# A change to a kernel

A Trainium2 kernel in raw Bass. Each change is traced through the code before it is run; then its result is given, and at the end why.

## The inputs

From the reference program:

~~~python
D_MODEL = 1024
BATCH = 1
SEQ = 256
DEPTH = 2
N_A = DEPTH // 2
N_B = DEPTH - N_A
N_DENSE = (DEPTH + 1) // 2
N_MOE = DEPTH // 2
MEM_LEN = 256
HEAD_DIM = 64
MEM_HEADS = 4
MEM_DIM = MEM_HEADS * HEAD_DIM
MIX_DIM = D_MODEL - MEM_DIM
GLA_HEADS = 4
GLA_DV = MIX_DIM // GLA_HEADS
GLA_DK = GLA_DV // 2
GLA_KDIM = GLA_HEADS * GLA_DK
GLA_GATE_RANK = 16
GLA_GATE_NORM = 16.0
GLA_CHUNK = 64
DIFF_HEADS = MIX_DIM // (2 * HEAD_DIM)
DIFF_VDIM = 2 * HEAD_DIM
Q_BLOCK = 128
ROPE_THETA = 10000.0
FFN_DENSE = 2816
N_EXPERTS = 8
TOP_K = 2
FFN_EXPERT = 3584
MOE_BLOCK = 256
EPS = 1e-6
A_SPLITS = (GLA_KDIM, 2 * GLA_KDIM, 2 * GLA_KDIM + MIX_DIM, 2 * GLA_KDIM + 2 * MIX_DIM,
            2 * GLA_KDIM + 2 * MIX_DIM + GLA_GATE_RANK)
W_IN_A = 2 * GLA_KDIM + 2 * MIX_DIM + GLA_GATE_RANK + MEM_DIM
W_IN_B = MIX_DIM + MEM_DIM
kernel_name = "yoco_gla_diffattn_moe_memory"
_drawn_inputs = setup_inputs
def setup_inputs(seed: int = 0) -> dict:
    key = jax.random.key(seed)
    ks = list(jax.random.split(key, 32))
    it = iter(ks)
    def normal(shape, scale):
        return jax.random.normal(next(it), shape, jnp.float32) * scale
    def w(shape, fan_in):
        return normal(shape, fan_in ** -0.5)
    def gain(shape):
        return 1.0 + normal(shape, 0.02)
    return {
        "x": normal((BATCH, SEQ, D_MODEL), 1.0),
        "mem": normal((BATCH, MEM_LEN, D_MODEL), 1.0),
        "g_mix": gain((DEPTH, D_MODEL)),
        "g_ffn": gain((DEPTH, D_MODEL)),
        "w_mem_kv": w((DEPTH, D_MODEL, 2 * MEM_DIM), D_MODEL),
        "w_out": w((DEPTH, D_MODEL, D_MODEL), D_MODEL),
        "w_in_a": w((N_A, D_MODEL, W_IN_A), D_MODEL),
        "w_gk_up": w((N_A, GLA_GATE_RANK, GLA_KDIM), GLA_GATE_RANK),
        "b_gk": normal((N_A, GLA_KDIM), 0.01),
        "g_gla": gain((N_A, GLA_DV)),
        "g_kv": gain((D_MODEL,)),
        "w_kv": w((D_MODEL, 2 * MIX_DIM), D_MODEL),
        "w_in_b": w((N_B, D_MODEL, W_IN_B), D_MODEL),
        "lambda_q1": normal((N_B, HEAD_DIM), 0.1),
        "lambda_k1": normal((N_B, HEAD_DIM), 0.1),
        "lambda_q2": normal((N_B, HEAD_DIM), 0.1),
        "lambda_k2": normal((N_B, HEAD_DIM), 0.1),
        "g_subln": gain((N_B, DIFF_VDIM)),
        "w_dense_gate": w((N_DENSE, D_MODEL, FFN_DENSE), D_MODEL),
        "w_dense_up": w((N_DENSE, D_MODEL, FFN_DENSE), D_MODEL),
        "w_dense_down": w((N_DENSE, FFN_DENSE, D_MODEL), FFN_DENSE),
        "w_router": w((N_MOE, D_MODEL, N_EXPERTS), D_MODEL),
        "w_exp_gate": w((N_MOE, N_EXPERTS, D_MODEL, FFN_EXPERT), D_MODEL),
        "w_exp_up": w((N_MOE, N_EXPERTS, D_MODEL, FFN_EXPERT), D_MODEL),
        "w_exp_down": w((N_MOE, N_EXPERTS, FFN_EXPERT, D_MODEL), FFN_EXPERT),
        "g_final": gain((D_MODEL,)),
    }
def setup_inputs(seed=0):
    import zlib
    import numpy as np
    out = dict(_drawn_inputs(seed))
    spreads = {}
    factors = {'b_gk': 8.0, 'g_kv': 3.203, 'g_subln': 2.723, 'g_final': 2.809}
    for name, (base, spread) in spreads.items():
        noise = np.random.default_rng([zlib.crc32(name.encode()), seed]).standard_normal(out[name].shape)
        drawn = base * np.exp(spread * noise) if base else spread * noise
        out[name] = __import__('jax').numpy.asarray(drawn.astype(out[name].dtype))
    for name, factor in factors.items():
        out[name] = (out[name] * factor).astype(out[name].dtype)
    return out
~~~

## The kernel

This version passes the check below. Parts that the changes do not touch are left out, as marked.

~~~python
import math
from contextlib import ExitStack
import concourse.bass as bass
from concourse import mybir
F32 = mybir.dt.float32
F32R = mybir.dt.float32r
U32 = mybir.dt.uint32
I32 = mybir.dt.int32
ALU = mybir.AluOpType
ACT = mybir.ActivationFunctionType
AX = mybir.AxisListType
P = 128
D = 1024
S = 256
KT = D // P
TT = S // P
# ... lines 17 to 22 left out
F_DENSE, F_EXP, NE = 2816, 3584, 8
# ... lines 24 to 30 left out
C_ID, C_IOTA, C_STRICT, C_CAUSAL, C_GLA, C_ROPE, C_EPS = 0, 128, 384, 512, 640, 704, 832
C_N = 833
def prefill_slots(w):
    slots, first = [], {}
    def add(stage, src, k0, kt, n0, n):
        first.setdefault(stage, len(slots))
        slots.append((src, k0, kt, n0, n))
# ... lines 38 to 44 left out
    for base in (768, 1536):
        add("in_a", w["w_in_a"][0], 0, 4, base, 512)
        add("in_a", w["w_in_a"][0], 4, 4, base, 512)
        add("in_a", w["w_in_a"][0], 0, 8, base + 512, 256)
# ... lines 49 to 53 left out
    n = F_DENSE // 256
    for i in range(n + 1):
        if i < n:
            add("dense", w["w_dense_gate"][0], 0, 8, 256 * i, 256)
            add("dense", w["w_dense_up"][0], 0, 8, 256 * i, 256)
        if i > 0:
            add("dense", w["w_dense_down"][0], 2 * (i - 1), 2, 0, D)
    blocks("in_b", w["w_in_b"][0], 2)
    blocks("kv", w["w_kv"], 3)
    for pair in (3, 0, 1, 2):
        add("out_b", w["w_out"][1], 2 * pair, 2, 0, D)
    add("router", w["w_router"][0], 0, 8, 0, NE)
    first["experts"] = len(slots)
    return slots, first
W_QMEM = 2 * GH * GDK + 2 * MIX + RANK
STEPS = F_EXP // 512
PER_EXPERT = 6 * STEPS
def trunk(nc, x, mem, g_mix, g_ffn, w_mem_kv, w_out, w_in_a, w_gk_up, b_gk, g_gla, g_kv, w_kv, w_in_b,
          lambda_q1, lambda_k1, lambda_q2, lambda_k2, g_subln, w_dense_gate, w_dense_up, w_dense_down,
          w_router, w_exp_gate, w_exp_up, w_exp_down, g_final, consts, out):
    W = dict(w_mem_kv=w_mem_kv, w_out=w_out, w_in_a=w_in_a, w_kv=w_kv, w_in_b=w_in_b,
             w_dense_gate=w_dense_gate, w_dense_up=w_dense_up, w_dense_down=w_dense_down, w_router=w_router)
    slots, first = prefill_slots(W)
    NPRE = first["experts"]
    routed_rows = nc.dram_tensor("routed_rows", ((NE + 1) * P, D), F32).ap()
    normed_rows = nc.dram_tensor("normed_rows", (S, D), F32).ap()
    with ExitStack() as ctx:
        def sb(name, shape, dt=F32):
            return ctx.enter_context(nc.sbuf_tensor(name, shape, dt))
        def sem(name):
            return ctx.enter_context(nc.semaphore(name))
# ... lines 85 to 93 left out
        act_hi = sb("act_hi", [P, KT, S], F32R)
        act_lo = sb("act_lo", [P, KT, S], F32R)
# ... lines 96 to 99 left out
        SCATTER_BANKS = (3, 7, 0, 7)
        ps = ctx.enter_context(nc.psum_tensor("ps", [P, 8, 512], F32))
        sb("split_pad", [P, 184])
        with ExitStack() as prefill:
# ... lines 104 to 107 left out
            T = sbp("T", [P, 8, D])
            v_tok = sbp("v_tok", [P, TT, MIX])
            kmT = sbp("kmT", [P, 2, 2, S])
            vm = sbp("vm", [P, 2, TT, MEM_DIM])
            qmT = sbp("qmT", [P, 2, S])
# ... lines 113 to 116 left out
            f_hi = sbp("f_hi", [P, 2, 2, S], F32R)
            f_lo = sbp("f_lo", [P, 2, 2, S], F32R)
# ... lines 119 to 121 left out
        ohT = sb("ohT", [P, S], F32R)
# ... lines 123 to 125 left out
        xg_hi, xg_lo = act_hi[:, :, 0:P], act_lo[:, :, 0:P]
        h_hi, h_lo = ([buf[:, 4 * i:4 * i + 4, P:S] for i in range(2)] for buf in (act_hi, act_lo))
        ident = cst[:, C_ID:C_ID + P]
# ... lines 129 to 147 left out
        f_gate, f_h = T[:, 0, 0:512], T[:, 1, 0:512]
# ... lines 149 to 162 left out
        logT = sc[0:NE, 2, 0:S]
# ... lines 164 to 174 left out
        h_ready = sem("h_ready")
        turned = sem("turned")
        turn_hi = sem("turn_hi")
        turn_lo = sem("turn_lo")
# ... lines 179 to 181 left out
        tile0_done = sem("tile0_done")
# ... lines 183 to 191 left out
        add_done = sem("add_done")
# ... lines 193 to 207 left out
        u_score = sem("u_score")
        u_max = sem("u_max")
        u_exp = sem("u_exp")
        u_prob = sem("u_prob")
        u_turned = sem("u_turned")
        u_pT = sem("u_pT")
        u_val = sem("u_val")
        u_out = sem("u_out")
        ff_silu = sem("ff_silu")
        ff_h = sem("ff_h")
        ff_hi = sem("ff_hi")
        ff_lo = sem("ff_lo")
        lam_v = sem("lam_v")
        lam_a = sem("lam_a")
        logits_out = sem("logits_out")
        logits_turned = sem("logits_turned")
        top_d = sem("top_d")
        top_e = sem("top_e")
        chosen = sem("chosen")
        ranks = sem("ranks")
# ... lines 228 to 268 left out
        HALVES = (slice(0, 3), slice(3, 6))
        def unit_keys(u):
            kind, _, _, t = units[u]
            return S if kind == "mem" else P * (t + 1)
        def unit_scores_bank(u):
            if u < NU0:
                b = (2, 6)[u % 2]
                return ps[:, b:b + 2, 0:S]
# ... lines 277 to 281 left out
        def unit_query(u, i):
            kind, _, h, t = units[u]
            ts = slice(P * t, P * t + P)
            if u < NU0:
                return qmT[HEAD_DIM * i:HEAD_DIM * i + HEAD_DIM, h, ts]
            if kind == "mem":
                return qmT[:, h, ts] if i == 0 else qm_tok[:, t, P * h:P * h + P]
            return qT[:, h, ts] if i == 0 else q_raw[:, t, P * h:P * h + P]
        def unit_key(u, i):
            kind, l, h, _ = units[u]
            if u < NU0:
# ... lines 293 to 299 stand in the diff
                return ps[:, 2 * r, :], ps[:, 2 * r + 1, 0:256]
            return ps[:, 2 + r, :], None
        def heads_bank(part):
            two, one = ((0, 1), (2, 3))[part]
            return ps[:, two, :], ps[:, one, 0:S]
        block = ctx.enter_context(nc.Block())
        @block.sync
        def _(sp):
            with nc.allow_non_contiguous_dma(reason="the identity is a block of the constants"):
                sp.dma_start(ident, consts[:, C_ID:C_ID + P]).then_inc(ident_in, 16)
# ... lines 310 to 323 left out
            def expert_loads(sweep):
                base = NPRE + sweep * NE * PER_EXPERT
                with sp.Fori(0, NE) as e:
                    u = 0
                    for j in range(STEPS + 1):
                        for wgt in ((w_exp_gate, w_exp_up) if j < STEPS else ()):
                            for half in range(2):
                                s = base + u
# ... lines 332 to 343 left out
                        for half in (range(2) if j > 0 else ()):
                            s = base + u
# ... lines 346 to 353 left out
            over = sp.value_load(flag[0:1, 0:1], min_val=0, max_val=S)
# ... lines 355 to 364 left out
        def _(pool):
# ... lines 366 to 376 left out
            for n, used in zip(range(1, len(gains)), (2, 6, 8, 10, 12)):
# ... lines 378 to 382 left out
                pool.wait_ge(h_ready, used)
# ... lines 384 to 404 left out
        def _(act):
# ... lines 406 to 411 left out
            def split_to(end):
                for s in range(split[0], end):
                    kt, n = slot_shape(s)
                    act.wait_ge(raw_in[s % RAW], 16 * (s // RAW + 1))
                    if s >= SPLIT:
                        act.wait_ge(slot_used, s - SPLIT + 1)
                    nc.scalar.activation(w_hi[:, s % SPLIT, 0:kt * n], raw[:, s % RAW, 0:kt * n], ACT.Copy)\
                      .then_inc(hi_ready, 1)
                split[0] = max(split[0], end)
            turns = [0]
            def turn(tiles=range(TT)):
                n = turns[0]
                for t in tiles:
                    for half in range(2):
                        act.wait_ge(turned, 4 * n + 2 * t + half + 1)
                        nc.scalar.activation(
                            act_hi[:, 4 * half:4 * half + 4, P * t:P * t + P],
                            ps[:, turn_bank(n, t, half), :].rearrange("p (k n) -> p k n", k=4), ACT.Copy).then_inc(turn_hi, 1)
# ... lines 430 to 442 stand in the diff
                nc.scalar.activation(dst, src, func, scale=scale).then_inc(proj_out, 1)
            def unit_exp(u):
                nk = unit_keys(u)
                act.wait_ge(u_max, u + 1)
                for i in range(2):
                    c = 2 * (u % 3) + i
# ... lines 449 to 451 left out
            def unit_copy(u):
                n = 2 * S if units[u][0] == "mem" else unit_keys(u)
                act.wait_ge(u_turned, u + 1)
                nc.scalar.activation(pT[:, u % 2, 0:n], unit_turn_bank(u)[:, 0:n], ACT.Copy)\
                  .then_inc(u_pT, 1)
            def unit_square(u):
                kind, _, h, t = units[u]
                if kind == "diff":
                    act.wait_ge(u_out, u + 1)
                    hs = slice(DV * h, DV * h + DV)
                    nc.scalar.activation(diff_sq[:, t, hs], diff_o[:, t, hs], ACT.Square,
                                         accum_out=hss[:, DH * t + h:DH * t + h + 1]).then_inc(diff_sqs, 1)
            turn(range(0, 1))
            split_to(1)
            turn(range(1, TT))
# ... lines 467 to 469 left out
            norm(x_in, (16, 16))
# ... lines 471 to 474 left out
            turn()
            split_to(4 + 3)
            a = first["in_a"]
            act.wait_ge(one_row, 1)
            proj(a + 1, gd[0:RANK, 0:S], ps[0:RANK, 4, 0:S])
            proj(a + 2, qmT[:, :, :], ps[:, 5, :].rearrange("p (m s) -> p m s", m=2), scale=HEAD_DIM ** -0.5)
            act.wait_ge(gk_logit, 1)
            nc.scalar.activation(ge.rearrange("p (b n) -> p b n", b=2), ps[0:GDK, 6:8, :], ACT.Copy).then_inc(gk_act, 1)
# ... lines 483 to 490 left out
            def tile_out(done, n, dst, src, func=ACT.Copy):
# ... lines 492 to 534 left out
            nc.scalar.activation(hrms[:, 0:TT * GH], hss[:, 0:TT * GH], ACT.Sqrt, bias=eps, scale=1.0 / GDV)\
              .then_inc(gla_rms, 1)
            prime(ACT.Silu)
            split_to(a + 14)
            turn(range(0, 1))
            tile_out(slot_used, a + 11, H[:, 1, 0:512], ps[:, 6, :], ACT.Silu)
            tile_out(slot_used, a + 12, H[:, 1, 512:768], ps[:, 3, 0:256], ACT.Silu)
# ... lines 542 to 549 stand in the diff
            n_ff = F_DENSE // 256
            for i in range(n_ff + 1):
                base = d + 3 * i - (1 if i > 0 else 0)
                if i < n_ff:
                    split_to(base + 2)
                if i > 0:
                    act.wait_ge(ff_h, i)
                    if i > 2:
                        act.wait_ge(slot_used, base - 3)
                    nc.scalar.activation(f_hi[:, (i - 1) % 2, :, :], f_h.rearrange("p (m s) -> p m s", m=2), ACT.Copy)\
                      .then_inc(ff_hi, 1)
                if i < n_ff:
                    act.wait_ge(slot_used, base + 1)
                    nc.scalar.activation(f_gate, ps[:, i % 2, :], ACT.Silu).then_inc(ff_silu, 1)
                if i > 0:
                    split_to(base + (3 if i < n_ff else 1))
            b, k, o = first["in_b"], first["kv"], first["out_b"]
            def evacuate(n, t, last_slot, *moves, scale=1.0):
                if t == 0:
                    act.wait_ge(block0_done, n)
                else:
                    act.wait_ge(slot_used, last_slot + 1)
                for dst, src in moves:
                    ins = nc.scalar.activation(dst, src, ACT.Copy, scale=scale)
                ins.then_inc(proj_out, 1)
            def rope_evacuate(r):
                t = r % 2
                ts = slice(P * t, P * t + P)
                four, two = rope_banks(r)
                act.wait_ge(rope_turned, r + 1)
                lower, upper = slice(0, HEAD_DIM), slice(HEAD_DIM, P)
                if r < 2:
                    qm = ps[:, 2 * r + 1, 256:512]
                    nc.scalar.activation(qmT[lower, :, ts], qm[lower].rearrange("p (m n) -> p m n", m=2), ACT.Copy)
                    nc.scalar.activation(qm_tok[upper, t, :], qm[upper], ACT.Copy)
                    nc.scalar.activation(qT[lower, 0:4, ts], four[lower].rearrange("p (m n) -> p m n", m=4), ACT.Copy)
                    nc.scalar.activation(q_raw[upper, t, 0:512], four[upper], ACT.Copy)
                    nc.scalar.activation(qT[lower, 4:6, ts], two[lower].rearrange("p (m n) -> p m n", m=2), ACT.Copy)
                    nc.scalar.activation(q_raw[upper, t, 512:768], two[upper], ACT.Copy).then_inc(rope_out, 1)
                elif r < 4:
                    nc.scalar.activation(kT[:, 0:4, ts], four.rearrange("p (m n) -> p m n", m=4), ACT.Copy)\
                      .then_inc(rope_out, 1)
                else:
                    nc.scalar.activation(kT[:, 4:6, :], four.rearrange("p (m n) -> p m n", m=2), ACT.Copy)\
# ... lines 594 to 601 stand in the diff
            evacuate(1, 0, b + 1, (q_raw[:, 0, 0:512], ps[:, 4, :]), scale=q_scale)
            split_to(b + 4)
            evacuate(1, 1, b + 1, (q_raw[:, 1, 0:512], ps[:, 5, :]), scale=q_scale)
            split_to(k + 1)
            evacuate(2, 0, b + 3, (q_raw[:, 0, 512:768], ps[:, 6, 0:256]), (qm_tok[:, 0, :], ps[:, 6, 256:512]),
                     scale=q_scale)
            turn(range(0, 1))
# ... lines 609 to 611 left out
            turn(range(1, TT))
# ... lines 613 to 649 left out
            nc.scalar.activation(act_hi[:, 6:8, :], ps[:, 7, :].rearrange("p (k n) -> p k n", k=2), ACT.Copy)\
# ... lines 651 to 665 left out
            def heads_high(part):
                two, one = heads_bank(part)
                act.wait_ge(heads_turned, part + 1)
                nc.scalar.activation(act_hi[:, 3 * part:3 * part + 2, :], two.rearrange("p (h n) -> p h n", h=2), ACT.Copy)
                nc.scalar.activation(act_hi[:, 3 * part + 2, :], one, ACT.Copy).then_inc(heads_hi, 1)
# ... lines 671 to 682 left out
            norm(add_done, (10, 12))
            turn()
# ... lines 685 to 687 left out
            def gathered(sweep, e):
                for half in range(2):
                    act.wait_ge(disp, sweep * 2 * NE + 2 * e + half + 1)
                    nc.scalar.activation(xg_hi[:, 4 * half:4 * half + 4, :],
                                         ps[:, 1 + 2 * half, :].rearrange("p (k n) -> p k n", k=4), ACT.Copy)\
                      .then_inc(xg_h, 1)
            def experts(sweep):
                done = sweep * NE
                base = NPRE + done * PER_EXPERT
                def evacuate_y(i):
                    act.wait_ge(slot_used, i * PER_EXPERT + base)
                    if sweep == 0:
                        act.wait_ge(routed, 1)
                    nc.scalar.activation(y_hi[:, 0:512], ps[:, 5, :], ACT.Copy).then_inc(e_yo, 1)
                    nc.scalar.activation(y_hi[:, 512:1024], ps[:, 6, :], ACT.Copy).then_inc(e_yo, 1)
                def split_slots(e, u0, n):
                    for s in range(base + u0, base + u0 + n):
                        act.wait_ge(raw_in[s % RAW], e * (16 * PER_EXPERT // RAW) + 16 * (s // RAW + 1))
                        act.wait_ge(slot_used, e * PER_EXPERT + s - E_SPLIT + 1)
                        nc.scalar.activation(e_whi[:, (s - NPRE) % E_SPLIT, :], raw[:, s % RAW, :], ACT.Copy)\
                          .then_inc(hi_ready, 1)
                def hidden(e, j):
                    act.wait_ge(e_tr, (e + done) * STEPS + j + 1)
                    nc.scalar.activation(h_hi[j % 2], ps[:, 4, :].rearrange("p (m n) -> p m n", m=4), ACT.Copy)\
                      .then_inc(e_hi, 1)
                def expert(e, last):
                    for j in range(STEPS):
# ... lines 715 to 720 left out
                        if j == 2:
                            act.wait_ge(oh_turned, e + done + 1)
                            nc.scalar.activation(ohT[:, :], ps[:, 7, 0:256], ACT.Copy).then_inc(ohT_ready, 1)
                        act.wait_ge(slot_used, e * PER_EXPERT + base + gate_end(j))
                        nc.scalar.activation(e_h[:, :], ps[:, j % 2, :], ACT.Silu).then_inc(e_silu, 1)
                        split_slots(e, gate_end(j + 1) - 2, 2)
                    if not last:
                        split_slots(e, PER_EXPERT, 1)
                    hidden(e, STEPS - 1)
                    if not last:
# ... lines 731 to 741 left out
            over = act.value_load(flag[0:1, 0:1], min_val=0, max_val=S)
# ... lines 743 to 746 left out
            norm(e_add, (4 * (NE + 1) - 2, 4 * (NE + 1)))
        @block.vector
        def _(dve):
# ... lines 750 to 755 left out
            def split_to(end):
                for s in range(split[0], end):
                    kt, n = slot_shape(s)
                    dve.wait_ge(hi_ready, s + 1)
                    nc.vector.tensor_tensor(w_lo[:, s % SPLIT, 0:kt * n], raw[:, s % RAW, 0:kt * n],
                                            w_hi[:, s % SPLIT, 0:kt * n].bitcast(F32), ALU.subtract)\
                      .then_inc(lo_ready, 1)
                split[0] = max(split[0], end)
            turns = [0]
            def turn(tiles=range(TT)):
                n = turns[0]
                for t in tiles:
                    for half in range(2):
                        dve.wait_ge(turn_hi, 4 * n + 2 * t + half + 1)
                        ks = slice(4 * half, 4 * half + 4)
                        nc.vector.tensor_tensor(
                            act_lo[:, ks, P * t:P * t + P], ps[:, turn_bank(n, t, half), :].rearrange("p (k n) -> p k n", k=4),
# ... lines 773 to 783 stand in the diff
                        dve.wait_ge(rms_ready, TT * (streams - 1) + t + 1)
                        link(nc.vector.reciprocal(rs[:, t:t + 1], rms[:, t:t + 1]))
                    nc.vector.scalar_tensor_tensor(out=H[:, t, :], in0=xres[:, t, :], scalar=rs[:, t:t + 1],
                                                   in1=gain[:, :], op0=ALU.mult, op1=ALU.mult).then_inc(signal, 1)
                norms[0] += 1
            def residual(t, half, bank):
                xs = xres[:, t, 512 * half:512 * half + 512]
                nc.vector.tensor_tensor(xs, xs, ps[:, bank, :], ALU.add).then_inc(add_done, 1)
# ... lines 792 to 824 left out
            nc.vector.memset(gd[0:2 * RANK, 0:S], 1.0).then_inc(one_row, 1)
# ... lines 826 to 828 left out
            turn(range(0, 1))
            split_to(1)
            turn(range(1, TT))
            split_to(2)
            norm(h_ready, 1)
            split_to(4 + 2)
            turn()
            split_to(4 + 3)
            a = first["in_a"]
# ... lines 838 to 885 left out
            def gla_scores(h):
# ... lines 887 to 889 left out
                for t in range(TT):
                    for c in range(2):
                        r = slice(CHUNK * c, CHUNK * c + CHUNK)
# ... lines 893 to 912 left out
            def gla_outputs(t):
# ... lines 914 to 918 left out
                ins.then_inc(h_ready, 1)
# ... lines 920 to 936 left out
            turn(range(0, 1))
# ... lines 938 to 940 left out
            turn(range(1, TT))
            split_to(first["dense"])
            dve.wait_ge(a_tile0, 4)
            residual(0, 0, 6)
            dve.wait_ge(slot_used, first["dense"] - 2)
            residual(1, 0, 7)
            split_to(first["dense"] + 1)
            def out_a_sums(t):
                if t == 0:
                    dve.wait_ge(tile0_done, 1)
# ... lines 951 to 958 stand in the diff
            for i in range(n_ff + 1):
                base = d + 3 * i - (1 if i > 0 else 0)
                if i < n_ff:
                    split_to(base + 2)
                if i > 0:
                    dve.wait_ge(ff_hi, i)
                    nc.vector.tensor_tensor(f_lo[:, (i - 1) % 2, :, :], f_h.rearrange("p (m s) -> p m s", m=2),
                                            f_hi[:, (i - 1) % 2, :, :].bitcast(F32), ALU.subtract).then_inc(ff_lo, 1)
                    split_to(base + (3 if i < n_ff else 1))
                if i < n_ff:
                    dve.wait_ge(ff_silu, i + 1)
                    dve.wait_ge(slot_used, base + 2)
                    if i > 0:
                        dve.wait_ge(ff_lo, i)
                    nc.vector.tensor_tensor(f_h, f_gate, ps[:, 2 + i % 2, :], ALU.mult).then_inc(ff_h, 1)
            b, k, o = first["in_b"], first["kv"], first["out_b"]
            split_to(b + 2)
            def dense_sums(t):
                if t == 0:
                    dve.wait_ge(tile0_done, 2)
                else:
# ... lines 980 to 987 stand in the diff
            split_to(k + 1)
            def rope(src, r, evacuated):
                dve.wait_ge(proj_out, evacuated)
                t = r % 2
                tiles, h0, h1 = ((slice(t, t + 1), 0, DH) if r < 2 else (slice(t, t + 1), 0, 4) if r < 4
                                 else (slice(0, TT), 4, DH))
                nt, nh = tiles.stop - tiles.start, 2 * (h1 - h0)
                v = src[:, tiles, P * h0:P * h1].rearrange("p t (h c d) -> p t h c d", h=nh, c=2)
# ... lines 996 to 1008 left out
            turn(range(0, 1))
            rope(q_raw, 0, N_IN_A + 3)
            split_to(k + 2)
            turn(range(1, TT))
# ... lines 1013 to 1044 left out
            for i in range(D0 + 3, U + 1):
# ... lines 1046 to 1049 left out
                if i == D0 + 4:
                    dve.wait_ge(mem_hi, 1)
                    nc.vector.tensor_tensor(act_lo[:, 6:8, :], ps[:, 7, :].rearrange("p (k n) -> p k n", k=2),
                                            act_hi[:, 6:8, :].bitcast(F32), ALU.subtract).then_inc(mem_lo, 1)
# ... lines 1054 to 1067 left out
            def heads_low(part):
                two, one = heads_bank(part)
                dve.wait_ge(heads_hi, part + 1)
                nc.vector.tensor_tensor(act_lo[:, 3 * part:3 * part + 2, :], two.rearrange("p (h n) -> p h n", h=2),
                                        act_hi[:, 3 * part:3 * part + 2, :].bitcast(F32), ALU.subtract)
                nc.vector.tensor_tensor(act_lo[:, 3 * part + 2, :], one, act_hi[:, 3 * part + 2, :].bitcast(F32),
# ... lines 1074 to 1082 left out
            def out_b_sums(t):
                if t == 0:
                    dve.wait_ge(tile0_done, 3)
# ... lines 1086 to 1089 left out
            norm(h_ready, 4, sums=out_b_sums)
            turn()
# ... lines 1092 to 1094 left out
            nc.vector.tensor_copy(logT, ps[0:NE, 4, 0:S]).then_inc(logits_out, 1)
# ... lines 1096 to 1134 left out
            def experts(sweep):
# ... lines 1136 to 1157 left out
                base = NPRE + done * PER_EXPERT
# ... lines 1159 to 1165 left out
                def split_slots(e, u0, n):
                    for s in range(base + u0, base + u0 + n):
# ... lines 1168 to 1171 left out
                def remainder_y(i):
                    for n in range(2):
                        ns = slice(512 * n, 512 * n + 512)
                        dve.wait_ge(e_yo, 2 * (i + sweep * (NE + 1)) + n + 1)
                        nc.vector.tensor_tensor(y_lo[:, ns], ps[:, 5 + n, :], y_hi[:, ns].bitcast(F32), ALU.subtract)\
# ... lines 1177 to 1183 left out
                def expert(e, last):
                    for j in range(STEPS):
# ... lines 1186 to 1202 left out
                        dve.wait_ge(slot_used, e * PER_EXPERT + base + gate_end(j) + 2)
# ... lines 1204 to 1233 left out
        def _(pe):
            def three(dst, l_hi, l_lo, r_hi, r_lo, start, stop):
                nc.tensor.matmul(dst, l_hi, r_hi, start=start, stop=False)
                nc.tensor.matmul(dst, l_lo, r_hi, start=False, stop=False)
                return nc.tensor.matmul(dst, l_hi, r_lo, start=False, stop=stop)
            used = [0]
            def take():
                s = used[0]
                used[0] += 1
                kt, n = slot_shape(s)
                pe.wait_ge(lo_ready, s + 1)
                return shaped(w_hi, s % SPLIT, kt, n), shaped(w_lo, s % SPLIT, kt, n)
            turns = [0]
            def turn(tiles=range(TT)):
                for t in tiles:
                    if turns[0] == 0:
                        pe.wait_ge(mem_in[t], 16)
                    else:
                        pe.wait_ge(h_ready, TT * (turns[0] - 1) + t + 1)
                    for half in range(2):
                        for k in range(4):
                            c = P * (4 * half + k)
                            ins = nc.tensor.transpose(ps[:, turn_bank(turns[0], t, half), P * k:P * k + P],
                                                      H[:, t, c:c + P], ident)
                        ins.then_inc(turned, 1)
                    turns[0] += t == TT - 1
            def await_turned(quarters):
                pe.wait_ge(turn_lo, 4 * (turns[0] - 1) + quarters)
            def feature_major(regions, width):
                hi, lo = take()
                for m, reg in enumerate(regions):
                    for k in range(KT):
                        if m == 0 and k % (KT // 2) == 0:
                            await_turned(3 if k == 0 else 4)
                        c = slice(width * m, width * m + width)
                        ins = three(reg, hi[:, k, c], lo[:, k, c], act_hi[:, k, :], act_lo[:, k, :], k == 0, k == KT - 1)
                return ins
            def mark(ins):
                ins.then_inc(slot_used, 1)
            def halves(b):
                return [ps[:, b, 0:256], ps[:, b, 256:512]]
            pe.wait_ge(ident_in, 16)
            turn()
            for l in range(2):
                mark(feature_major(halves(4 + 2 * l), P))
                hi, lo = take()
                for t in range(TT):
                    for k in range(KT):
                        ts = slice(P * t, P * t + P)
                        ins = three(halves(5 + 2 * l)[t], act_hi[:, k, ts], act_lo[:, k, ts], hi[:, k, :], lo[:, k, :],
                                    k == 0, k == KT - 1)
                mark(ins)
            turn()
            pe.wait_ge(proj_out, 4)
            mark(feature_major([ps[0:RANK, 4, 0:S]], RANK))
            mark(feature_major(halves(5), P))
            pe.wait_ge(proj_out, 5)
            pe.wait_ge(small_in, N_SMALL)
            for h in range(GH):
                ins = nc.tensor.matmul(ps[0:GDK, 6 + h // 2, S * (h % 2):S * (h % 2) + S],
                                       wgk[:, GDK * h:GDK * h + GDK], gd[0:RANK + 1, 0:S], start=True, stop=True)
            ins.then_inc(gk_logit, 1)
            def unit_scores(u):
# ... lines 1297 to 1301 left out
                for i in range(2):
                    ins = nc.tensor.matmul(scores[:, i, :], unit_query(u, i), unit_key(u, i), start=True, stop=not masked)
                    if masked:
                        ins = nc.tensor.matmul(scores[:, i, unit_keys(u) - P:unit_keys(u)], ident,
                                               cst[:, C_CAUSAL:C_CAUSAL + P], start=False, stop=True)
                ins.then_inc(u_score, 1)
            def unit_turn(u):
# ... lines 1309 to 1311 left out
                for k in range((2 * S if units[u][0] == "mem" else unit_keys(u)) // P):
                    ins = nc.tensor.transpose(unit_turn_bank(u)[:, P * k:P * k + P],
                                              sc[:, u % 3, P * k:P * k + P], ident)
                ins.then_inc(u_turned, 1)
            def unit_values(u):
# ... lines 1317 to 1321 left out
                if kind == "mem":
                    parts = [(vm[:, l], HEAD_DIM * (2 * h + i), HEAD_DIM, HEAD_DIM * i, S * i) for i in range(2)]
# ... lines 1324 to 1331 left out
            def half_block(held, bank, t, i, turn_no, first_tile=block0_done):
                if t == 0:
                    held.append(take())
                hi, lo = held[i]
                pe.wait_ge(turn_lo, 4 * turn_no + 2 * t + i + 1)
                ts = slice(P * t, P * t + P)
                for kk in range(KT // 2):
                    k = KT // 2 * i + kk
                    ins = three(ps[:, bank, :], act_hi[:, k, ts], act_lo[:, k, ts], hi[:, kk, :], lo[:, kk, :],
                                k == 0, k == KT - 1)
# ... lines 1342 to 1345 left out
            def narrow_block(held, reg, t):
                if t == 0:
                    held.append(take())
                hi, lo = held[0]
                ts = slice(P * t, P * t + P)
                for k in range(KT):
                    ins = three(reg, act_hi[:, k, ts], act_lo[:, k, ts], hi[:, k, :], lo[:, k, :], k == 0, k == KT - 1)
# ... lines 1353 to 1365 left out
            for i in range(4):
                if i >= 2:
                    pe.wait_ge(proj_out, 6 + i - 1)
                hi, lo = take()
                for m in range(2):
                    for k in range(KT):
                        c = slice(GDK * m, GDK * m + GDK)
                        ins = three(ps[0:GDK, i % 2, S * m:S * m + S], hi[:, k, c], lo[:, k, c], act_hi[:, k, :],
                                    act_lo[:, k, :], k == 0, k == KT - 1)
                    if m == 1:
                        mark(ins)
# ... lines 1377 to 1379 left out
            def gla_scores(h):
                hd = slice(S * h, S * h + S)
                if h >= 1:
                    pe.wait_ge(gla_sce, h)
                for n in range(NCH):
                    t, c = n // 2, n % 2
                    cs = slice(CHUNK * n, CHUNK * n + CHUNK)
                    nc.tensor.matmul(ps[CHUNK * c:CHUNK * c + CHUNK, 1, P * t + CHUNK * c:P * t + CHUNK * c + CHUNK],
                                     ki[:, hd][:, cs], qi[:, hd][:, cs], start=True, stop=True, skip_group_check=True)
                for t in range(TT):
                    ins = nc.tensor.transpose(ps[:, 1, 256 + GDK * t:256 + GDK * t + GDK],
                                              gk_[:, hd][:, P * t:P * t + P], ident[0:GDK, 0:GDK])
                ins.then_inc(gla_sc, 1)
            def gla_chunk_kv(h):
# ... lines 1394 to 1396 left out
                for n in range(NCH - 1):
                    t, r = n // 2, slice(CHUNK * (n % 2), CHUNK * (n % 2) + CHUNK)
# ... lines 1399 to 1402 left out
            def gla_outputs(h):
                pe.wait_ge(gla_st, h + 1)
                for t in range(TT):
# ... lines 1406 to 1408 left out
                    for c in range(2):
# ... lines 1410 to 1412 left out
                        q_st = gq[:, S * h + CHUNK * n:S * h + CHUNK * n + CHUNK]
# ... lines 1414 to 1416 left out
            x_turn, mix_turn = 1, 2
# ... lines 1418 to 1449 left out
            turn(range(0, 1))
            narrow_block(g2, ps[:, 3, 0:256], 1)
            pe.wait_ge(proj_out, 16)
            for i in range(2):
                half_block(o0, 6, 0, i, mix_turn, a_tile0)
            turn(range(1, TT))
            for i in range(2):
                half_block(o0, 7, 1, i, mix_turn, a_tile0)
# ... lines 1458 to 1487 stand in the diff
                pe.wait_ge(roped, r + 1)
                if r < 2:
                    for m in range(DH):
                        dst = four[:, P * m:P * m + P] if m < 4 else two[:, P * (m - 4):P * (m - 4) + P]
                        nc.tensor.transpose(dst, rot[:, t, P * m:P * m + P], ident)
                    for m in range(2):
                        ins = nc.tensor.transpose(ps[:, 2 * t + 1, 256 + P * m:256 + P * m + P],
                                                  qm_tok[:, t, P * m:P * m + P], ident)
                elif r < 4:
                    for m in range(4):
                        ins = nc.tensor.transpose(four[:, P * m:P * m + P], rot[:, t, P * m:P * m + P], ident)
                else:
                    for m in range(2):
                        for t in range(TT):
                            ins = nc.tensor.transpose(four[:, S * m + P * t:S * m + P * t + P],
                                                      rot[:, t, P * (4 + m):P * (4 + m) + P], ident)
# ... lines 1504 to 1506 left out
            turn(range(0, 1))
            pe.wait_ge(add_done, 6)
            for i in range(2):
                half_block(q0, 4, 0, i, mix)
            turn(range(1, TT))
            for i in range(2):
                half_block(q0, 5, 1, i, mix)
            pe.wait_ge(add_done, 8)
            for i in range(2):
                half_block(q1, 6, 0, i, mix)
            turn(range(0, 1))
            for i in range(2):
                half_block(q1, 7, 1, i, mix)
            turn(range(1, TT))
# ... lines 1521 to 1554 left out
            for m in range(2):
                for t in range(TT):
                    f = MIX + P * m
                    ins = nc.tensor.transpose(ps[:, 7, S * m + P * t:S * m + P * t + P], H[:, t, f:f + P], ident)
            ins.then_inc(mem_turned, 1)
            def out_product(k, t, w, kk):
                hi, lo = w
                for n in range(2):
                    ns = slice(512 * n, 512 * n + 512)
                    ts = slice(P * t, P * t + P)
                    ins = three(ps[:, ACC_BANK[t, n], :], act_hi[:, k, ts], act_lo[:, k, ts], hi[:, kk, ns],
                                lo[:, kk, ns], k == 6, k == 5)
# ... lines 1567 to 1572 left out
            def heads_turn(part):
                two, one = heads_bank(part)
                pe.wait_ge(heads_out, part + 1)
                for h in range(3):
                    for t in range(TT):
                        c = DV * (3 * part + h)
                        dst = two[:, S * h + P * t:S * h + P * t + P] if h < 2 else one[:, P * t:P * t + P]
                        ins = nc.tensor.transpose(dst, H[:, t, c:c + DV], ident)
                ins.then_inc(heads_turned, 1)
            U = len(units)
            for i in range(D0 + 4, U + 3):
# ... lines 1584 to 1592 left out
                if i == D0 + 6:
                    pe.wait_ge(mem_lo, 1)
                    w_mem = take()
# ... lines 1596 to 1598 left out
            w0, w1 = take(), take()
# ... lines 1600 to 1603 left out
            mark(ins)
# ... lines 1605 to 1607 left out
            w2 = take()
            pe.wait_ge(heads_lo, 2)
            for t in range(TT):
                ins = out_product(3, t, w1, 1)
                if t == TT - 1:
                    mark(ins)
                for k in range(4, 6):
                    ins = out_product(k, t, w2, k - 4)
                if t == 0:
                    ins.then_inc(tile0_done, 1)
            mark(ins)
            turn()
            pe.wait_ge(add_done, 12)
            mark(feature_major([ps[0:NE, 4, 0:S]], NE))
            pe.wait_ge(logits_out, 1)
            for t in range(TT):
                ins = nc.tensor.transpose(ps[:, 5, NE * t:NE * t + NE], logT[:, P * t:P * t + P], ident[0:NE, 0:NE])
# ... lines 1625 to 1641 left out
            def experts(sweep):
                done = sweep * NE
                base = NPRE + done * PER_EXPERT
# ... lines 1645 to 1652 left out
                def scatter(i, t):
                    for n in range(2):
# ... lines 1655 to 1658 left out
                        dst, sel, ns = ps[:, SCATTER_BANKS[2 * t + n], :], ohT[:, P * t:P * t + P], slice(512 * n, 512 * n + 512)
                        nc.tensor.matmul(dst, sel, y_hi[:, ns], start=True, stop=False)
                        nc.tensor.matmul(dst, sel, y_lo[:, ns], start=False, stop=True).then_inc(e_comb, 1)
                def slot(e, u, kt, n):
                    pe.wait_ge(lo_ready, e * PER_EXPERT + base + u + 1)
                    return shaped(e_whi, u % E_SPLIT, kt, n), shaped(e_wlo, u % E_SPLIT, kt, n)
                def product(e, u0, bank):
                    for half in range(2):
                        hi, lo = slot(e, u0 + half, 4, 512)
                        for kk in range(4):
                            k = 4 * half + kk
                            ins = three(bank, xg_hi[:, k, :], xg_lo[:, k, :], hi[:, kk, :], lo[:, kk, :],
                                        k == 0, k == KT - 1)
# ... lines 1672 to 1684 left out
                def down(e, j, u0, parts=range(2)):
                    pe.wait_ge(e_lo, (e + done) * STEPS + j + 1)
                    for half in parts:
                        hi, lo = slot(e, u0 + half, 2, D)
                        for m in range(2):
                            f = 2 * half + m
                            for n in range(2):
                                ns = slice(512 * n, 512 * n + 512)
# ... lines 1693 to 1743 left out
    half = HEAD_DIM // 2
# ... lines 1745 to 1752 left out
def kernel(**inputs):
# ... lines 1754 to 1759 left out
    for name in _INS:
        a = _np.ascontiguousarray(inputs[name])
        arrays[f"in_{name}_dram"] = a
        args.append(nc.dram_tensor(f"in_{name}_dram", a.shape, _mybir.dt.from_np(a.dtype), kind="ExternalInput").ap())
    c = constants(_np)
    arrays["in_consts_dram"] = c
    args.append(nc.dram_tensor("in_consts_dram", c.shape, F32, kind="ExternalInput").ap())
    args.append(nc.dram_tensor("out_0_dram", (1, S, D), F32, kind="ExternalOutput").ap())
# ... lines 1768 to 1770 left out
~~~

## The check

Each version is built for the chip and then run in the instruction-level simulator with its race detector on. The run must end, and the outputs must be finite and agree with the reference within bounds. A version can fail by a data race, a semaphore race, a deadlock, NaN or inf, wrong values, a read of memory that it has not written, or a refusal by the build. The simulator fills memory that was never written with NaN and refuses most reads of bytes that still belong to an earlier tile. The race detector takes semaphore waits and drains, with what follows from them, as order. Queue order serves between TensorE's matmuls and transposes, except in the row-tile case below; on another engine it does not order a compute instruction's write after an earlier compute instruction's read, whatever the distance. It also counts as data races, when nothing orders them, two engines on one PSUM bank and 32-partition quadrant, reads included; two matmuls from different row tiles of one tiling mode into one bank and quadrant; and two Pool instructions in which different Q7 cores both read or both write the same 16 partitions, the cores being counted from each operand's start partition. A wait on an engine's compute instruction covers its earlier compute instructions. Most reads of SBUF or PSUM bytes last written under another tensor's name are refused, padding included.

## Change 1, to the kernel above

~~~diff
--- before.py
+++ after.py
@@ -293,7 +293,7 @@
                 return kmT[HEAD_DIM * i:HEAD_DIM * i + HEAD_DIM, l, h, :]
             return kmT[:, l, h, :] if kind == "mem" else kT[:, h, 0:unit_keys(u)]
         def turn_bank(n, t, half):
-            return (0, 7, 2, 3)[2 * t + half] if n == 2 else 2 * t + half
+            return {2: (0, 7, 2, 3), 3: (1, 3, 4, 5)}.get(n, (0, 1, 2, 3))[2 * t + half]
         GLA_OUT = (4, 5, 1, 2)
         def rope_banks(r):
             if r < 2:
@@ -430,13 +430,15 @@
                     turns[0] += t == TT - 1
             def prime(func):
                 nc.scalar.activation(primed, ones[0:1, 0:1], func)
-            def norm(ready, counts):
+            def norm(ready, counts, tile0=None):
                 prime(ACT.Sqrt)
                 for t in range(TT):
                     act.wait_ge(ready, counts[t])
                     link(nc.scalar.activation(H[:, t, :], xres[:, t, :], ACT.Square, accum_out=ss[:, t:t + 1]))
                     nc.scalar.activation(rms[:, t:t + 1], ss[:, t:t + 1], ACT.Sqrt, bias=eps, scale=1.0 / D)\
                       .then_inc(rms_ready, 1)
+                    if t == 0 and tile0 is not None:
+                        tile0()
             def proj(after, dst, src, func=ACT.Copy, ahead=3, scale=1.0):
                 split_to(after + ahead)
                 act.wait_ge(slot_used, after)
@@ -542,8 +544,8 @@
             split_to(a + 15)
             turn(range(1, TT))
             split_to(first["dense"] + 1)
-            norm(add_done, (3, 4))
-            turn()
+            norm(add_done, (3, 4), tile0=lambda: turn(range(0, 1)))
+            turn(range(1, TT))
             split_to(first["dense"] + 3)
             prime(ACT.Silu)
             d = first["dense"]
@@ -594,8 +596,7 @@
                       .then_inc(rope_out, 1)
             act.wait_ge(zeros_out, 16 * (NE + 1))
             split_to(b + 2)
-            norm(add_done, (6, 8))
-            turn(range(0, 1))
+            norm(add_done, (6, 8), tile0=lambda: turn(range(0, 1)))
             split_to(b + 3)
             turn(range(1, TT))
             q_scale = HEAD_DIM ** -0.5
@@ -773,11 +774,13 @@
                             act_hi[:, ks, P * t:P * t + P].bitcast(F32), ALU.subtract).then_inc(turn_lo, 1)
                     turns[0] += t == TT - 1
             norms = [0]
-            def norm(signal, streams, new=True, sums=None):
+            def norm(signal, streams, new=True, sums=None, tile0=None):
                 n = norms[0]
                 for t in range(TT):
                     if sums is not None:
                         sums(t)
+                    if t == 1 and tile0 is not None:
+                        tile0()
                     if t == 0:
                         dve.wait_ge(gain_in, 16 * (n + 1))
                     if new:
@@ -951,8 +954,8 @@
                 else:
                     dve.wait_ge(slot_used, first["dense"])
                 residual(t, 1, 4 + t)
-            norm(h_ready, 2, sums=out_a_sums)
-            turn()
+            norm(h_ready, 2, sums=out_a_sums, tile0=lambda: turn(range(0, 1)))
+            turn(range(1, TT))
             split_to(first["dense"] + 3)
             d = first["dense"]
             n_ff = F_DENSE // 256
@@ -980,8 +983,7 @@
                     dve.wait_ge(slot_used, b)
                 for half in range(2):
                     residual(t, half, 4 + 2 * t + half)
-            norm(h_ready, 3, sums=dense_sums)
-            turn(range(0, 1))
+            norm(h_ready, 3, sums=dense_sums, tile0=lambda: turn(range(0, 1)))
             split_to(b + 3)
             turn(range(1, TT))
             norm(h_ready, 3, new=False)
@@ -1458,30 +1460,56 @@
             for t in range(TT):
                 for i in range(2):
                     half_block(o1, 4 + t, t, i, mix_turn, tile0_done)
-            turn()
+            n_ff = F_DENSE // 256
+            def first_pair():
+                pair = []
+                for t in range(TT):
+                    turn(range(t, t + 1))
+                    ts = slice(P * t, P * t + P)
+                    for j in range(2):
+                        if t == 0:
+                            pair.append(take())
+                        hi, lo = pair[j]
+                        for m in range(2):
+                            c = slice(P * m, P * m + P)
+                            for k in range(KT):
+                                if j == 0 and m == 0 and k % (KT // 2) == 0:
+                                    pe.wait_ge(turn_lo, 4 * (mix_turn + 1) + 2 * t + 1 + k // (KT // 2))
+                                ins = three(halves(2 * j)[m][:, ts], hi[:, k, c], lo[:, k, c], act_hi[:, k, ts],
+                                            act_lo[:, k, ts], k == 0, k == KT - 1)
+                        if t == TT - 1:
+                            mark(ins)
+            def dense_down(i, t, held):
+                hi, lo = held
+                c, ts = i % 2, slice(P * t, P * t + P)
+                for m in range(2):
+                    for n in range(2):
+                        ns = slice(512 * n, 512 * n + 512)
+                        ins = three(ps[:, 4 + 2 * t + n, :], f_hi[:, c, m, ts], f_lo[:, c, m, ts],
+                                    hi[:, m, ns], lo[:, m, ns], i == 0 and m == 0, i == n_ff - 1 and m == 1)
+                return ins
+            first_pair()
             pe.wait_ge(add_done, 4)
-            n_ff = F_DENSE // 256
-            for i in range(n_ff + 1):
-                if i < n_ff:
-                    if i >= 2:
-                        pe.wait_ge(ff_silu, i - 1)
-                        pe.wait_ge(ff_h, i - 1)
-                    for j in range(2):
-                        mark(feature_major(halves(2 * j + i % 2), P))
-                if i > 0:
+            for i in range(1, n_ff):
+                if i >= 2:
+                    pe.wait_ge(ff_silu, i - 1)
+                    pe.wait_ge(ff_h, i - 1)
+                for j in range(2):
+                    mark(feature_major(halves(2 * j + i % 2), P))
+                if i < n_ff - 1:
                     pe.wait_ge(ff_lo, i)
-                    hi, lo = take()
-                    c = (i - 1) % 2
+                    held = take()
                     for t in range(TT):
-                        ts = slice(P * t, P * t + P)
-                        for m in range(2):
-                            for n in range(2):
-                                ns = slice(512 * n, 512 * n + 512)
-                                ins = three(ps[:, 4 + 2 * t + n, :], f_hi[:, c, m, ts], f_lo[:, c, m, ts],
-                                            hi[:, m, ns], lo[:, m, ns], i == 1 and m == 0, i == n_ff and m == 1)
-                        if i == n_ff and t == 0:
-                            ins.then_inc(tile0_done, 1)
+                        ins = dense_down(i - 1, t, held)
                     mark(ins)
+            pe.wait_ge(ff_lo, n_ff - 1)
+            last = [take()]
+            dense_down(n_ff - 2, 0, last[0])
+            pe.wait_ge(ff_lo, n_ff)
+            last.append(take())
+            dense_down(n_ff - 1, 0, last[1]).then_inc(tile0_done, 1)
+            mark(dense_down(n_ff - 2, 1, last[0]))
+            mark(dense_down(n_ff - 1, 1, last[1]))
             def rope_turn(r):
                 t = r % 2
                 four, two = rope_banks(r)
~~~

### Trace

1. The diff in order, without judgement.
- `turn_bank`: turn 3 moves from banks 0-3 to banks 1, 3 (tile 0) and 4, 5 (tile 1). Turn 2 keeps 0, 7, 2, 3.
- Act `norm`: an optional `tile0` call runs after the first `rms_ready` increment.
- Act, dense norm: `turn(range(0, 1))` moves inside `norm`, and `turn(range(1, TT))` follows it. Act, in_b norm: tile 0's turn moves inside.
- Vector `norm`: `tile0` runs at t == 1, after `sums(1)`. The dense and in_b norms use it.
- TensorE: `turn()` becomes `first_pair()`, which transposes one tile, then multiplies gate and up for that tile (banks 0 and 2). `dense_down` writes banks 4-7. The last two down blocks are regrouped by tile.

2. Turn numbers and `h_ready`. Turns 0 and 1 are mem and x, turn 2 is mix, so `turns[0] == 3` at `first_pair`. The wait `TT * (turns[0] - 1) + t + 1` gives 5 for tile 0 and 6 for tile 1. The x norm and the `gla_outputs` tiles supply 4 increments, and `norm(h_ready, 2, ...)` supplies the 5th and 6th. The counts agree.

3. Do the new transpose banks collide? Banks 4 and 5 hold the o1 products that `residual(t, 1, 4 + t)` reads. Tile 1's transposes wait for `h_ready` 6, whose increment follows both residuals on VectorE, and a wait on an engine's compute instruction covers its earlier compute instructions. Banks 1 and 3 are written after `h_ready` 5. ScalarE's `tile_out` read of `ps[:, 3, 0:256]` precedes the `rms_ready` increment that VectorE awaits before signalling. This printed earlier reader of bank 3 is therefore ordered; bank 1's earlier GLA readers stand partly in lines left out.

4. Do the pair's products collide with evacuations? They write banks 0 and 2, while ScalarE and VectorE read banks 1, 3, 4 and 5 for turn 3. The banks are disjoint, so no conflict arises. Within bank 0 the regions are columns 0:128 and 256:384 for t = 0, then 128:256 and 384:512. Each group runs from `k == 0` to `k == KT - 1` before the next starts. The Trainium skill's PSUM page says that a starting matmul clears the bits of its bank and quadrants but not the data, so a finished group keeps its values.

5. `turn_lo` waits: `4 * (mix_turn + 1) + 2 * t + 1 + k // 4` with `mix_turn = 2` gives 13 and 14 for tile 0, then 15 and 16 for tile 1. These match turn 3's increments. The wait for 16 also puts the reads of banks 4 and 5 before `dense_down` overwrites them.

6. Overwrites of `act_hi` and `act_lo`: ScalarE writes tile 0 only after `turned` 13, which comes from transposes issued after the o1 products. MATMULs complete in program order, so those reads have finished. Tile 1's columns are similarly covered.

7. Norm handshake for tile 0. ScalarE waits for `add_done` 3, raises `rms_ready`, then waits in `turn(range(0, 1))` for `turned` 13 and 14. VectorE writes `H[:, 0, :]` and raises `h_ready` to 5, runs `sums(1)` (its wait on `slot_used` of `first["dense"]` is met by o1's marks), and raises `add_done` to 4. It then waits for `turn_hi` 13. TensorE transposes tile 0 after `h_ready` 5. ScalarE answers, and VectorE raises `turn_lo` to 14. No cycle so far.

8. Which weight slots does the pair take? Write d for `first["dense"]`. `first.setdefault(stage, len(slots))` runs before the append, so slot d is the first gate block and slot d + 1 is the first up block. The o1 blocks end at slot d - 1, as the residual's `dve.wait_ge(slot_used, first["dense"])` shows. At t = 0, `if t == 0: pair.append(take())` runs for both j. With j = 0 it waits for `lo_ready` of d + 1; with j = 1 it executes `pe.wait_ge(lo_ready, s + 1)` with s = d + 1, thus `lo_ready` of d + 2. Both takes come before the t = 1 trip and its `turn(range(1, 2))`.

9. Has slot d + 1 been split by then? On ScalarE the order is `split_to(first["dense"] + 1)`, then the norm with tile 0's turn, then `turn(range(1, TT))`, then `split_to(first["dense"] + 3)`. The loop is `range(split[0], end)`, so an end of d + 1 stops at slot d. Slot d + 1 belongs to the call after the tile 1 turn. VectorE has the same order: `split_to(first["dense"] + 1)`, the norm, `turn(range(1, TT))`, then `split_to(first["dense"] + 3)`. No split call stands inside `norm` or the lambda.

10. Could an earlier call have gone further? The preceding calls end at `a + 14` and `a + 15` on ScalarE and at `first["dense"]` on VectorE. The final in_a evacuation uses slot count `a + 12`, and o0 and o1 take two slots each, so d is a + 16 and those ends lie below d + 1. Some split calls are left out; the printed ones climb in step with the program, and none reaches d + 2.

11. Following the blocked instructions.
- TensorE: tile 0's transposes are done and the gate product of tile 0 with slot d is issued. The queue then stands at `lo_ready` >= d + 2.
- ScalarE: after `add_done` 4 it finishes the tile 1 statistics, and `turn(range(1, TT))` waits for `turned` 4 * 3 + 2 + 0 + 1 = 15. Only 14 have come, because tile 1's transposes stand behind the blocked take. Its split of slot d + 1 is behind this wait.
- VectorE: it raises `h_ready` to 6, then waits for `turn_hi` 15 from ScalarE. Its split of slot d + 1, the sole remaining source of `lo_ready` d + 2, is behind that wait.
The cycle is TensorE on VectorE's split, VectorE on ScalarE's copy, ScalarE on TensorE's transpose. Every link is a fixed program order. The old code transposed both tiles before its first take, so the same split positions gave no cycle.

12. The remaining dense loop, briefly. For i = 1 to 10 the takes are gate, up and, while i < 10, the down block i - 1. Then come down 9 and down 10, in the order in which `prefill_slots` lists them. The last sums keep `tile0_done` after tile 0's products and mark both held slots at the end; `dense_sums(0)` waits for `tile0_done` 2. Holding slot `down 9` longer delays its mark, while the split ring's depth is left out. The in_b regrouping keeps the queue's turn order, and none of this is reached before step 11.

13. Weighing. Bank use, apart from bank 1's earlier readers, the `turn_lo` counts and the overwrite order close on printed lines. The finding is the take of slot d + 1 before tile 1's transposes, with its split placed after tile 1's turn on both splitting engines. It does not depend on timing, so it should be met on every schedule. The forecast is a deadlock in the first dense pair.

Verdict before the run: it deadlocks (chance of passing: 4 in 100).

### Result

The version deadlocked.

~~~text
DeadlockException: Deadlock detected!
simulate(): machine quiescent with 46 timeline(s) still parked — deadlock:
  core 0 I-1044: parked on SemWait { wait: SyncWait { sync_type: semaphore, id: 119, ant_name: Some("turned"), wait_mode: sem_ge_imm, wait_value: Some(15), wait_reg: None }, receive_overhead_ns: 8 }
  core 0 I-107: parked on SemWait { wait: SyncWait { sync_type: semaphore, id: 116, ant_name: Some("lo_ready"), wait_mode: sem_ge_imm, wait_value: Some(22), wait_reg: None }, receive_overhead_ns: 0 }
  core 0 I-2634: parked on SemWait { wait: SyncWait { sync_type: semaphore, id: 120, ant_name: Some("turn_hi"), wait_mode: sem_ge_imm, wait_value: Some(15), wait_reg: None }, receive_overhead_ns: 7 }
  core 0 I-5109: parked on SemWait { wait: SyncWait { sync_type: semaphore, id: 116, ant_name: Some("lo_ready"), wait_mode: sem_ge_imm, wait_value: Some(22), wait_reg: None }, receive_overhead_ns: 29 }
[cut]
~~~

## Trying a fix

Steps 8, 9 and 11 found this fault: `lo_ready` 22 is d + 2 with d = 20, while `turned` 15 and `turn_hi` 15 are tile 1's waits. Both engines must split slot d + 1 before tile 1's turn; directly after `norm`, the o1 marks are in.

~~~diff
--- before.py
+++ after.py
@@ -546,4 +546,5 @@
             split_to(first["dense"] + 1)
             norm(add_done, (3, 4), tile0=lambda: turn(range(0, 1)))
+            split_to(first["dense"] + 2)
             turn(range(1, TT))
             split_to(first["dense"] + 3)
@@ -956,4 +957,5 @@
                 residual(t, 1, 4 + t)
             norm(h_ready, 2, sums=out_a_sums, tile0=lambda: turn(range(0, 1)))
+            split_to(first["dense"] + 2)
             turn(range(1, TT))
             split_to(first["dense"] + 3)
~~~

ScalarE and VectorE now supply `lo_ready` d + 2 without waiting for `turned` 15, so the second take returns and tile 1's transposes follow. The ring wait asks for `slot_used` d + 2 - SPLIT, at most d once SPLIT is two or more. The later dense takes and the held down slots agree with the printed counts. The remaining risk is a race over bank 1 or another hidden conflict with left-out lines. Chance of passing: 86 in 100.

The patched version passed the check.

The run confirms that moving the split of slot d + 1 ahead of tile 1's turn ends the deadlock, and that no second fault shows in simulation; the patched version was not run on a chip. The patch cures the fault and keeps the tile-by-tile pair. Tile 1's copies now queue behind that split. Extending the split call before each `norm` is another place, untested. The bound on `SPLIT` rested on a left-out value.

## Why change 1 failed

The rule comes from the code: a stream may wait for a weight slot ahead of the next tile's transposes only if neither splitting engine needs those transposes before it splits that slot. Before the change, `turn()` issued both tiles' transposes ahead of any dense take, which protected the late split calls. The Trainium skill's hang guide names unsatisfiable semaphore waits as a cause of hangs, so a chip would hang too; not run there.

The trace in hindsight. Steps 8, 9 and 11 decided it, and they hold. Step 10 rested partly on left-out split calls; the parked waits settle that none reached the slot. Step 3 left bank 1's earlier readers open, and step 12 left the split ring's depth open. The deadlock did not settle the second for the failing version; the passing run of the patched version showed no fault at either place in simulation.

To carry over. When a producer's transposes are interleaved tile by tile with products, check that each weight slot taken before the next tile's transposes is split, on both splitting engines, before their waits for that next tile.
